# A change to a kernel

A Trainium2 kernel in Tile. Each change is traced through the code before it is run; then its result is given, and at the end why.

## The inputs

From the reference program:

~~~python
D_MODEL = 2048
BATCH = 1
SEQ = 128
DEPTH = 1
DEC_BATCH = 1
DEC_SEQ = 128
PAST_LEN = 128
GRID_W = 64
HEAD_DIM = 128
A_HEADS = 8
A_KV_HEADS = 2
A_GROUP = A_HEADS // A_KV_HEADS
A_WINDOW = 128
BLOCK = 128
B_HEADS = 8
NA_ROWS_MAX = 8
NA_COLS = 16
D_FF = 4 * D_MODEL
ROPE_THETA = 10000.0
EPS = 1e-6
NEG = -1e30
Q_BLOCK = 128
A_Q = A_HEADS * HEAD_DIM
A_KV = A_KV_HEADS * HEAD_DIM
B_QKV = B_HEADS * HEAD_DIM
SPLIT_POINTS = (A_Q, A_Q + A_KV, A_Q + 2 * A_KV, A_Q + 2 * A_KV + B_QKV,
                A_Q + 2 * A_KV + 2 * B_QKV, A_Q + 2 * A_KV + 3 * B_QKV,
                A_Q + 2 * A_KV + 3 * B_QKV + D_MODEL)
IN_WIDTH = A_Q + 2 * A_KV + 3 * B_QKV + 2 * D_MODEL
SCALE = HEAD_DIM ** -0.5
kernel_name = "hybrid_dit_window_gqa_natten_prefix_step"
_drawn_inputs = setup_inputs
def setup_inputs(seed: int = 0) -> dict:
    key = jax.random.key(seed)
    ks = jax.random.split(key, 24)
    f32 = jnp.float32
    def nrm(k, shape, scale):
        return jax.random.normal(k, shape, f32) * scale
    return {
        "x_prompt": nrm(ks[0], (BATCH, SEQ, D_MODEL), 1.0),
        "x_sample": nrm(ks[1], (DEC_BATCH, DEC_SEQ, D_MODEL), 1.0),
        "cache_a_k": nrm(ks[2], (DEC_BATCH, DEPTH, PAST_LEN, A_KV_HEADS, HEAD_DIM), 1.0),
        "cache_a_v": nrm(ks[3], (DEC_BATCH, DEPTH, PAST_LEN, A_KV_HEADS, HEAD_DIM), 1.0),
        "cache_b_k": nrm(ks[4], (DEC_BATCH, DEPTH, PAST_LEN, B_HEADS, HEAD_DIM), 1.0),
        "cache_b_v": nrm(ks[5], (DEC_BATCH, DEPTH, PAST_LEN, B_HEADS, HEAD_DIM), 1.0),
        "c": nrm(ks[6], (DEC_BATCH, D_MODEL), 1.0),
        "c_ctx": nrm(ks[7], (D_MODEL,), 1.0),
        "norm1_w": 1.0 + nrm(ks[8], (DEPTH, D_MODEL), 0.01),
        "norm2_w": 1.0 + nrm(ks[9], (DEPTH, D_MODEL), 0.01),
        "w_ada": nrm(ks[10], (DEPTH, D_MODEL, 6 * D_MODEL), D_MODEL ** -0.5),
        "b_ada": nrm(ks[11], (DEPTH, 6 * D_MODEL), 0.01),
        "w_in": nrm(ks[12], (DEPTH, D_MODEL, IN_WIDTH), D_MODEL ** -0.5),
        "q_norm_a": 1.0 + nrm(ks[13], (DEPTH, HEAD_DIM), 0.01),
        "k_norm_a": 1.0 + nrm(ks[14], (DEPTH, HEAD_DIM), 0.01),
        "q_norm_b": 1.0 + nrm(ks[15], (DEPTH, HEAD_DIM), 0.01),
        "k_norm_b": 1.0 + nrm(ks[16], (DEPTH, HEAD_DIM), 0.01),
        "sink_a": nrm(ks[17], (DEPTH, A_HEADS), 0.5),
        "rpb_b": nrm(ks[18], (DEPTH, B_HEADS, 2 * NA_ROWS_MAX - 1, 2 * NA_COLS - 1), 0.1),
        "w_br_a": nrm(ks[19], (DEPTH, A_Q, D_MODEL), A_Q ** -0.5),
        "w_br_b": nrm(ks[20], (DEPTH, B_QKV, D_MODEL), B_QKV ** -0.5),
        "w_out": nrm(ks[21], (DEPTH, D_MODEL, D_MODEL), D_MODEL ** -0.5),
        "w_up": nrm(ks[22], (DEPTH, D_MODEL, D_FF), D_MODEL ** -0.5),
        "w_down": nrm(ks[23], (DEPTH, D_FF, D_MODEL), D_FF ** -0.5),
    }
def setup_inputs(seed=0):
    import zlib
    import numpy as np
    out = dict(_drawn_inputs(seed))
    spreads = {}
    factors = {'cache_a_k': 2.736,
     'norm1_w': 6.395,
     'norm2_w': 32.191,
     'b_ada': 3.235,
     'q_norm_a': 8.0,
     'k_norm_a': 5.731,
     'q_norm_b': 8.0,
     'k_norm_b': 5.521,
     'sink_a': 8.0,
     'rpb_b': 8.0,
     'cache_a_v': 8.0,
     'cache_b_k': 8.0,
     'cache_b_v': 8.0}
    for name, (base, spread) in spreads.items():
        noise = np.random.default_rng([zlib.crc32(name.encode()), seed]).standard_normal(out[name].shape)
        drawn = base * np.exp(spread * noise) if base else spread * noise
        out[name] = __import__('jax').numpy.asarray(drawn.astype(out[name].dtype))
    for name, factor in factors.items():
        out[name] = (out[name] * factor).astype(out[name].dtype)
    return out
~~~

## The kernel

This version passes the check below.

~~~python
from contextlib import ExitStack
import numpy as np
import concourse.bass as bass
import concourse.tile as tile
from concourse import mybir
from concourse._compat import with_exitstack
from concourse.masks import make_identity
F32 = mybir.dt.float32
F32R = mybir.dt.float32r
AF = mybir.ActivationFunctionType
OP = mybir.AluOpType
AX = mybir.AxisListType
P = 128
D = 2048
KC = D // P
HD = 128
NH = 8
GRID_W = 64
NA_COLS = 16
DFF = 8192
EPS = 1e-6
NEG = -1e30
SCALE = HD ** -0.5
RAW = 5
GEN = 37
LA = 4
G1_AT, G1_GAP, G1_KIND = 110, 2, "P"
SS_AT, SS_GAP = 72, 3.7
G2_KIND = "V"
START_AT = (1, 2, 3, 4)
COL = {"qA": 0, "kvA": 1024, "qB": 1536, "kB": 2560, "vB": 3584, "gA": 4608, "gB": 6656}
@with_exitstack
def tile_hybrid_step(ctx: ExitStack, tc: tile.TileContext, a):
    nc = tc.nc
    ctx.enter_context(tc.manual_schedule())
    cp = ctx.enter_context(tc.tile_pool(name="consts", bufs=1))
    rawp = ctx.enter_context(tc.tile_pool(name="raw", bufs=RAW))
    gp = ctx.enter_context(tc.tile_pool(name="gen", bufs=GEN))
    sp = ctx.enter_context(tc.tile_pool(name="small", bufs=6))
    pacc = ctx.enter_context(tc.tile_pool(name="pacc", bufs=4, space=bass.MemoryType.PSUM))
    paux = ctx.enter_context(tc.tile_pool(name="paux", bufs=4, space=bass.MemoryType.PSUM))
    act, dve, pe, pool, sync = nc.scalar, nc.vector, nc.tensor, nc.gpsimd, nc.sync
    def G(name, dt=F32):
        return gp.tile([P, 1024], dt, name=name, tag="g")
    def SM(n, name):
        return sp.tile([P, 32], F32, name=name, tag="s", bufs=24)[:, :n]
    def bank(name, pool_=None):
        return (pool_ or paux).tile([P, 512], F32, name=name, tag="b")
    def copy(out, in_):
        act.activation(out, in_, AF.Copy)
    def split(hi, lo, full):
        copy(hi, full)
        dve.tensor_tensor(lo, full, hi.bitcast(F32), op=OP.subtract)
    ident = cp.tile([P, P], F32, name="ident")
    make_identity(nc, ident)
    xin = [a["x_prompt"][0], a["x_sample"][0]]
    xs = [[G(f"x{s}{h}") for h in range(2)] for s in range(2)]
    def load_xs(s):
        for h in range(2):
            sync.dma_start(xs[s][h], xin[s][:, 1024 * h:1024 * h + 1024])
    load_xs(0)
    rows1 = cp.tile([P, P], F32, name="rows1")
    rows2 = cp.tile([32, P], F32, name="rows2")
    sync.dma_start(rows1[0:16, :], a["c_ctx"].rearrange("(k p) -> k p", p=P))
    sync.dma_start(rows1[16:32, :], a["c"][0].rearrange("(k p) -> k p", p=P))
    sync.dma_start(rows1[32:128, :], a["b_ada"][0].rearrange("(k p) -> k p", p=P))
    sync.dma_start(rows2[0:16, :], a["norm1_w"][0].rearrange("(k p) -> k p", p=P))
    sync.dma_start(rows2[16:32, :], a["norm2_w"][0].rearrange("(k p) -> k p", p=P))
    load_xs(1)
    pw = cp.tile([P, 64], F32, name="pw")
    pool.memset(pw, -0.5)
    def rsqrt(out, in_, add):
        n = in_.shape[-1]
        t = SM(n, "rs")
        pool.tensor_scalar(t, in_, add, None, op0=OP.add)
        pool.tensor_tensor(out, t, pw[:, :n], op=OP.pow)
    sel = cp.tile([P, 2], F32, name="sel")
    dve.tensor_reduce(sel, ident.rearrange("p (j m) -> p m j", m=32)[:, 0:2, :], axis=AX.X, op=OP.add)
    sel2 = cp.tile([P, 2, P], F32R, name="sel2")
    for s in range(2):
        dve.tensor_copy(sel2[:, s, :], sel[:, s:s + 1].to_broadcast([P, P]))
    ones = cp.tile([P, P], F32R, name="ones")
    dve.tensor_scalar(ones, ident, 0.0, 1.0, op0=OP.mult, op1=OP.add)
    rx = []
    def stats(s):
        ss, ms, r = SM(2, "ss"), SM(1, "ms"), SM(1, "r")
        act.activation(G("junk"), xs[s][0], AF.Square, accum_out=ss[:, 0:1])
        sq = G("junk")
        dve.tensor_tensor(sq, xs[s][1], xs[s][1], op=OP.mult)
        dve.tensor_reduce(ss[:, 1:2], sq, axis=AX.X, op=OP.add)
        dve.tensor_scalar(ms, ss[:, 0:1], ss[:, 1:2], 1.0 / D, op0=OP.add, op1=OP.mult)
        rsqrt(r, ms, EPS)
        rx.append(r)
    stats(0)
    ps = bank("ps_rows")
    pe.transpose(ps[:, 0:128], rows1, ident)
    pe.transpose(ps[:, 128:160], rows2, ident[0:32, 0:32])
    colT = cp.tile([P, 160], F32, name="colT")
    dve.tensor_copy(colT, ps[:, 0:160])
    baT = colT[:, 32:128].rearrange("p (a k) -> p a k", k=KC)
    nwT = colT[:, 128:160].rearrange("p (a k) -> p a k", k=KC)
    sg = SM(32, "sg")
    act.activation(sg, colT[:, 0:32], AF.Sigmoid)
    cpad = cp.tile([P, KC, 32], F32, name="cpad")
    dve.memset(cpad, 0.0)
    dve.tensor_tensor(cpad[:, :, 0:2].rearrange("p k s -> p s k"),
                      colT[:, 0:32].rearrange("p (s k) -> p s k", s=2),
                      sg.rearrange("p (s k) -> p s k", s=2), op=OP.mult)
    stats(1)
    def raw_tile(src, name):
        t = rawp.tile([P, 4, 512], F32, name=name, tag="raw")
        sync.dma_start(t, src)
        return t
    def wsrc(w, k0, c0):
        return w[k0 * P:(k0 + 4) * P, c0:c0 + 512].rearrange("(k p) n -> p k n", p=P)
    wsteps = []
    cal = {}
    def at(i, fn):
        cal.setdefault(i, []).append(fn)
    pre = {}
    def add_w(src, mm, key, parts=None):
        box = {}
        for half in range(2):
            wsteps.append({"src": src, "half": half, "mm": mm, "box": box, "key": key, "i": len(wsteps), "parts": parts})
    def prep(st):
        box, half = st["box"], st["half"]
        if half == 0:
            box["raw"] = rawp.tile([P, 2048], F32, name="wraw", tag="raw")
            nk = 2 if st["parts"] else 4
            sync.dma_start(box["raw"].rearrange("p (k n) -> p k n", k=nk), st["src"])
        hi, lo = (t.rearrange("p (k n) -> p k n", k=2) for t in (G("wH", F32R), G("wL", F32R)))
        if st["parts"]:
            full = box["raw"].rearrange("p (k h n) -> p k h n", k=2, h=2)[:, :, half, :]
        else:
            full = box["raw"].rearrange("p (k n) -> p k n", k=4)[:, 2 * half:2 * half + 2, :]
        split(hi, lo, full)
        st["hl"] = (hi, lo)
    prep_next = [0]
    def prep_to(end):
        while prep_next[0] < min(len(wsteps), end):
            prep(wsteps[prep_next[0]])
            prep_next[0] += 1
    def run(la):
        for st in wsteps:
            for j in sorted(j for j in pre if j <= st["i"]):
                for fn in pre.pop(j):
                    fn()
            prep_to(st["i"] + la + 1)
            st["mm"](st)
            st["hl"] = None
            for fn in cal.pop(st["i"], []):
                fn()
    def mm3(acc, stat, st, first, last, order=(0, 1)):
        wh, wl = st["hl"]
        for k in range(2):
            kk = 2 * st["half"] + k
            for tb in order:
                sh, sl = stat(kk, tb)
                f, l = first and k == 0, last and k == 1
                pe.matmul(acc[tb], sh, wh[:, k, :], start=f, stop=False)
                pe.matmul(acc[tb], sh, wl[:, k, :], start=False, stop=False)
                pe.matmul(acc[tb], sl, wh[:, k, :], start=False, stop=l)
    w_ada = a["w_ada"][0]
    def ada_load(box, part, c0, kq, pair):
        t = rawp.tile([P, 2048], F32, name="araw", tag="raw")
        k0 = 4 * kq * P
        if pair:
            w = w_ada[k0:k0 + 4 * P, part * D:(part + 2) * D].rearrange("(k p) (w n) -> p k w n", p=P, w=2)
            for w2 in range(2):
                sync.dma_start(t.rearrange("p (k w n) -> p k w n", k=4, w=2)[:, :, w2, :], w[:, :, w2, c0:c0 + 256])
        else:
            sync.dma_start(t.rearrange("p (k n) -> p k n", k=4), wsrc(w_ada, 4 * kq, part * D + c0))
        box[kq] = t.rearrange("p (k n) -> p k n", k=4)
    def ada_mm(box, kq):
        raw = box.pop(kq)
        if kq == 0:
            box["ps"] = bank("ps_ada")
        for j in range(4):
            pe.matmul(box["ps"][32 * j:32 * j + 32, :], cpad[:, 4 * kq + j, :], raw[:, j, :],
                      start=kq == 0, stop=kq == 3, tile_position=(0, 32 * j))
    def ada_evac(box):
        box["S"] = sp.tile([P, 512], F32, name="S", tag="S", bufs=2)
        copy(box["S"], box.pop("ps"))
    mod = {}
    def ada_cols(box, nsub, c):
        if nsub not in mod:
            mod[nsub] = (cp.tile([P, KC, 2], F32, name=f"shT{nsub}"), cp.tile([P, KC, 2], F32, name=f"scT{nsub}"))
        shT, scT = mod[nsub]
        ps = bank("ps_sel")
        for i in range(4):
            pe.matmul(ps[:, 2 * i:2 * i + 2], box["S"][:, i * P:(i + 1) * P], sel, start=True, stop=True)
        k2 = slice(2 * c, 2 * c + 2)
        pv = ps[:, 0:8].rearrange("p (w k s) -> p w k s", w=2, s=2)
        for w, dst in ((1, scT), (0, shT)):
            b = baT[:, 3 * nsub + w, k2].unsqueeze(2).to_broadcast([P, 2, 2])
            dve.tensor_tensor(dst[:, k2, :], pv[:, w], b, op=OP.add)
        dve.scalar_tensor_tensor(scT[:, k2, :], scT[:, k2, :], 1.0,
                                 nwT[:, nsub, k2].unsqueeze(2).to_broadcast([P, 2, 2]), op0=OP.add, op1=OP.mult)
    hH, hL = [None] * 4, [None] * 4
    def make_h(c):
        shT, scT = mod[0]
        g = c // 2
        if c % 2 == 0:
            hH[g], hL[g] = (G(f"h{x}{g}", F32R).rearrange("p (k s t) -> p k s t", k=4, s=2) for x in "HL")
        for k in range(2):
            for s in range(2):
                kk, kg = 2 * c + k, 2 * (c % 2) + k
                v = xnT[g][:, kg, s, :]
                if s:
                    dve.tensor_scalar(v, v, scT[:, kk, s:s + 1], shT[:, kk, s:s + 1], op0=OP.mult, op1=OP.add)
                else:
                    act.activation(v, v, AF.Identity, scale=scT[:, kk, s:s + 1], bias=shT[:, kk, s:s + 1])
        k2 = slice(2 * (c % 2), 2 * (c % 2) + 2)
        split(hH[g][:, k2], hL[g][:, k2], xnT[g][:, k2])
    def h_stat(g):
        return lambda kk, tb: (hH[g][:, kk, tb, :], hL[g][:, kk, tb, :])
    xnT = [G(f"xnT{g}").rearrange("p (k s t) -> p k s t", k=4, s=2) for g in range(4)]
    def x_T(s, gs):
        for g in gs:
            xg = xs[s][g // 2][:, 512 * (g % 2):512 * (g % 2) + 512]
            if g % 2:
                act.activation(xg, xg, AF.Copy, scale=rx[s])
            else:
                dve.tensor_scalar(xg, xg, rx[s], None, op0=OP.mult)
            ps = bank("ps_xn")
            for k in range(4):
                pe.transpose(ps[:, k * P:(k + 1) * P], xg[:, k * P:(k + 1) * P], ident)
            psv = ps.rearrange("p (k t) -> p k t", k=4)
            if g % 2:
                copy(xnT[g][:, :, s, :], psv)
            else:
                dve.tensor_copy(xnT[g][:, :, s, :], psv)
    w_in = a["w_in"][0]
    first_units = [("qA", 0), ("qA", 1), ("kvA", 0), ("qB", 0), ("qB", 1), ("kB", 0), ("kB", 1), ("vB", 0)]
    late_units = [("vB", 1)]
    units = {}
    def start_tile(n, c):
        def mm(st):
            u = first_units[2 * n + st["half"]]
            acc = [bank("acc", pacc) for _ in range(2)]
            wh, wl = st["hl"]
            g = c // 2
            for k in range(2):
                kg = 2 * (c % 2) + k
                for tb in range(2):
                    sh, sl = hH[g][:, kg, tb, :], hL[g][:, kg, tb, :]
                    pe.matmul(acc[tb], sh, wh[:, k, :], start=k == 0, stop=False)
                    pe.matmul(acc[tb], sh, wl[:, k, :], start=False, stop=False)
                    pe.matmul(acc[tb], sl, wh[:, k, :], start=False, stop=k == 1)
            if c == 0:
                units[u] = G(f"u_{u[0]}{u[1]}").rearrange("p (s n) -> p s n", s=2)
            for tb in range(2):
                if c == 0:
                    copy(units[u][:, tb, :], acc[tb])
                else:
                    dve.tensor_tensor(units[u][:, tb, :], units[u][:, tb, :], acc[tb], op=OP.add)
        add_w(w_in[2 * c * P:(2 * c + 2) * P, 1024 * n:1024 * n + 1024].rearrange("(k p) n -> p k n", p=P), mm,
              (first_units[2 * n], first_units[2 * n + 1]), parts=True)
    def pre_at(i, fn):
        pre.setdefault(i, []).append(fn)
    def chain(box, c):
        ada_evac(box)
        ada_cols(box, 0, c)
        make_h(c)
    first = []
    for c in range(8):
        box = {}
        for kq in range(4):
            i = 8 * (c - 1) + START_AT[kq]
            if c:
                pre_at(max(i - 2, 1), lambda box=box, c=c, kq=kq: ada_load(box, 0, 256 * c, kq, True))
                at(i, lambda box=box, kq=kq: ada_mm(box, kq))
            else:
                first.append(lambda box=box, kq=kq: ada_mm(box, kq))
                ada_load(box, 0, 0, kq, True)
        if c:
            at(8 * (c - 1) + START_AT[3], lambda box=box, c=c: ada_evac(box))
            at(8 * (c - 1) + START_AT[3] + 1, lambda box=box, c=c: (ada_cols(box, 0, c), make_h(c)))
        else:
            first.insert(0, lambda: x_T(0, range(4)))
            first.insert(2, lambda: x_T(1, [0]))
            for g in range(1, 4):
                at(g, lambda g=g: x_T(1, [g]))
            first.append(lambda box=box, c=c: chain(box, c))
            for f in first[:-1]:
                pre_at(0, f)
            pre_at(0, first[-1])
    for c in range(8):
        for n in range(4):
            start_tile(n, c)
    def unit(w, c0, ktiles, stat, evac, key, order="both"):
        box = {}
        n = len(ktiles)
        for j, k0 in enumerate(ktiles):
            def mm(st, j=j):
                if j == 0 and st["half"] == 0:
                    box["acc"] = [bank("acc", pacc) for _ in range(2)]
                mm3(box["acc"], stat(j), st, j == 0 and st["half"] == 0, j == n - 1 and st["half"] == 1)
                if j == n - 1 and st["half"] == 1:
                    evac(box["acc"])
            add_w(wsrc(w, k0, c0), mm, key)
    def unit_raw(u):
        def evac(acc):
            units[u] = G(f"u_{u[0]}{u[1]}").rearrange("p (s n) -> p s n", s=2)
            for tb in range(2):
                copy(units[u][:, tb, :], acc[tb])
        return evac
    for u in late_units:
        unit(w_in, COL[u[0]] + 512 * u[1], [0, 4, 8, 12], h_stat, unit_raw(u), u)
    gates = {}
    sig_from = [10 ** 9]
    def unit_gate(u):
        def evac(acc):
            gates[u] = G(f"g_{u[0]}{u[1]}").rearrange("p (s n) -> p s n", s=2)
            for tb in range(2):
                act.activation(gates[u][:, tb, :], acc[tb], AF.Sigmoid if u in direct else AF.Copy)
        return evac
    direct = {("gA", 1), ("gA", 2), ("gA", 3)}
    for u in [("gB", n) for n in range(4)] + [("gA", n) for n in range(4)]:
        unit(w_in, COL[u[0]] + 512 * u[1], [0, 4, 8, 12], h_stat, unit_gate(u), u)
    def end_of(key):
        last = [st["i"] for st in wsteps if st["key"] == key]
        if not last:
            last = [st["i"] for st in wsteps if isinstance(st["key"][0], tuple) and st["key"][st["half"]] == key]
        return max(last)
    K2 = {}
    def load_consts():
        K2["rc"] = cp.tile([P, 2, 4, 32], F32, name="rope")
        sync.dma_start(K2["rc"].rearrange("p a b c -> p (a b c)"), a["rope"])
        wb = cp.tile([P, 4, HD], F32, name="wb")
        for n, name in enumerate(("q_norm_a", "k_norm_a", "q_norm_b", "k_norm_b")):
            sync.dma_start(wb[:, n, :], a[name][0].partition_broadcast(P))
        dve.tensor_scalar(wb, wb, float(HD) ** 0.5, None, op0=OP.mult)
        K2["wb"] = {"qA": wb[:, 0, :], "kvA": wb[:, 1, :], "qB": wb[:, 2, :], "kB": wb[:, 3, :]}
        sk = cp.tile([P, 2, NH], F32, name="sink")
        sync.dma_start(sk[:, 0, :], a["sink_a"][0].partition_broadcast(P))
        dve.tensor_scalar(sk[:, 1, :], sk[:, 0, :], -1.0, None, op0=OP.mult)
        K2["sink"], K2["nsink"] = sk[:, 0, :], sk[:, 1, :]
        ca = G("cacheA").rearrange("p (a h d) -> p a h d", a=4, h=2)
        sync.dma_start(ca[:, 0], a["cache_a_k"][0, 0])
        sync.dma_start(ca[:, 1], a["cache_a_v"][0, 0])
        cbk, cbv = (G(n).rearrange("p (h d) -> p h d", h=NH) for n in ("cbk", "cbv"))
        sync.dma_start(cbk, a["cache_b_k"][0, 0])
        sync.dma_start(cbv, a["cache_b_v"][0, 0])
        K2["ca"], K2["cbk"], K2["cbv"] = ca, cbk, cbv
    def load_bias():
        rev = G("rev").rearrange("p (h r c) -> p h r c", h=NH, r=2)
        rpb = a["rpb_b"]
        nr, ncol = rpb.shape[2], rpb.shape[3]
        for r in range(2):
            for r2 in range(2):
                off = rpb.offset + (r2 - r + nr // 2) * ncol + ncol // 2 - (GRID_W - 1)
                src = bass.AP(tensor=rpb.tensor, offset=off, ap=[[1, GRID_W], [nr * ncol, NH], [1, GRID_W]])
                sync.dma_start(rev[r * GRID_W:(r + 1) * GRID_W, :, r2, :], src)
        J = cp.tile([P, P], F32, name="J")
        pool.memset(J, 0.0)
        for r in range(2):
            pool.affine_select(J, J, [[1, P]], OP.not_equal, 1.0, base=1 - GRID_W - 2 * GRID_W * r, channel_multiplier=1)
        K2["rev"], K2["J"] = rev.rearrange("p h r c -> p (h r c)"), J
    def turn_bias():
        bias = G("bias").rearrange("p (h r c) -> p h r c", h=NH, r=2)
        for i in range(2):
            ps = bank("ps_bias")
            pe.matmul(ps, K2["J"], K2["rev"][:, i * 512:(i + 1) * 512], start=True, stop=True)
            copy(bias[:, 4 * i:4 * i + 4].rearrange("p h r c -> p (h r c)"), ps)
        del K2["rev"]
        for r in range(2):
            q = slice(r * GRID_W, (r + 1) * GRID_W)
            for r2 in range(2):
                n = GRID_W - NA_COLS
                v = bias[q, :, r2, 0:n]
                pool.affine_select(v, v, [[0, NH], [1, n]], OP.is_ge, NEG, base=NA_COLS // 2, channel_multiplier=-1)
                v = bias[q, :, r2, NA_COLS:]
                pool.affine_select(v, v, [[0, NH], [-1, n]], OP.is_ge, NEG, base=NA_COLS // 2 - 1 - NA_COLS,
                                   channel_multiplier=1)
        K2["bias"] = bias.rearrange("p h r c -> p h (r c)")
    def cache_T():
        ca, cbk = K2["ca"], K2["cbk"]
        ps = bank("ps_cT")
        for h in range(2):
            pe.transpose(ps[:, h * P:(h + 1) * P], ca[:, 0, h, :], ident)
        copy(ca[:, 2:4].rearrange("p a h d -> p (a h d)")[:, 0:256], ps[:, 0:256])
        K2["kTcA"] = ca[:, 2]
        t = G("kTcB").rearrange("p (h d) -> p h d", h=NH)
        for g in range(2):
            ps = bank("ps_cT")
            for h in range(4):
                pe.transpose(ps[:, h * P:(h + 1) * P], cbk[:, 4 * g + h, :], ident)
            copy(t[:, 4 * g:4 * g + 4, :].rearrange("p h d -> p (h d)"), ps)
        K2["kTcB"] = t
    at(44, load_consts)
    at(46, load_bias)
    at(56, turn_bias)
    at(54, cache_T)
    T = {}
    def qk_post(u, nh):
        name = u[0]
        raw = units[u]
        x4 = raw.rearrange("p s (h d) -> p s h d", d=HD)[:, :, 0:nh, :]
        sq = G("sq").rearrange("p (s h d) -> p s h d", s=2, d=HD)[:, :, 0:nh, :]
        for s in range(2):
            act.activation(sq[:, s].rearrange("p h d -> p (h d)"), raw[:, s, 0:nh * HD], AF.Square)
        ssq, r = SM(2 * nh, "ssq"), SM(2 * nh, "rq")
        dve.tensor_reduce(ssq.rearrange("p (s h) -> p s h", s=2), sq, axis=AX.X, op=OP.add)
        rsqrt(r, ssq, HD * EPS)
        w = K2["wb"][name]
        for s in range(2):
            for h in range(nh):
                dve.scalar_tensor_tensor(x4[:, s, h, :], x4[:, s, h, :], r[:, s * nh + h:s * nh + h + 1], w,
                                         op0=OP.mult, op1=OP.mult)
        if name in ("qA", "kvA"):
            rc = K2["rc"]
            y = x4[:, 1].rearrange("p h (b c) -> p h b c", c=32)
            t2 = sq[:, 0].rearrange("p h (b c) -> p h b c", c=32)
            for h in range(nh):
                dve.tensor_tensor(t2[:, h, 0::2, :], y[:, h, 1::2, :], rc[:, 1, 0::2, :], op=OP.mult)
                dve.tensor_tensor(t2[:, h, 1::2, :], y[:, h, 0::2, :], rc[:, 1, 1::2, :], op=OP.mult)
            cosb = rc[:, 0].rearrange("p b c -> p (b c)").unsqueeze(1).to_broadcast([P, nh, HD])
            dve.tensor_tensor(x4[:, 1], x4[:, 1], cosb, op=OP.mult)
            dve.tensor_tensor(x4[:, 1], x4[:, 1], sq[:, 0], op=OP.add)
        if name == "kvA":
            pool.dma_start(a["new_a_k"][0, 0].rearrange("t h d -> t (h d)"), raw[:, 0, 0:256])
            pool.dma_start(a["new_a_v"][0, 0].rearrange("t h d -> t (h d)"), raw[:, 0, 256:512])
        if name == "kB":
            pool.dma_start(a["new_b_k"][0, 0, :, 4 * u[1]:4 * u[1] + 4, :].rearrange("t h d -> t (h d)"), raw[:, 0, :])
    def qk_T(u, nh):
        x4 = units[u].rearrange("p s (h d) -> p s h d", d=HD)
        t = G(f"T_{u[0]}{u[1]}").rearrange("p (s h d) -> p s h d", s=2, d=HD)
        for s in range(2):
            ps = bank("ps_qT")
            for h in range(nh):
                pe.transpose(ps[:, h * P:(h + 1) * P], x4[:, s, h, :], ident)
            copy(t[:, s, 0:nh, :].rearrange("p h d -> p (h d)"), ps[:, 0:nh * P])
        T[u] = t
    def v_out(u):
        pool.dma_start(a["new_b_v"][0, 0, :, 4 * u[1]:4 * u[1] + 4, :].rearrange("t h d -> t (h d)"), units[u][:, 0, :])
    e0 = end_of(("vB", 0))
    post_at = {("kvA", 0): e0 - 4, ("qA", 0): e0 - 2, ("qA", 1): e0 + 1, ("kB", 0): e0 + 4, ("qB", 0): e0 + 7,
               ("kB", 1): e0 + 10, ("qB", 1): e0 + 13}
    for u, nh in ((("kvA", 0), 2), (("qA", 0), 4), (("qA", 1), 4), (("kB", 0), 4), (("qB", 0), 4), (("kB", 1), 4), (("qB", 1), 4)):
        e = post_at[u]
        at(e, lambda u=u, nh=nh: qk_post(u, nh))
        at(e + 5, lambda u=u, nh=nh: qk_T(u, nh))
    for n in range(2):
        at(end_of(("vB", n)), lambda n=n: v_out(("vB", n)))
    oH, oL = {}, {}
    def att_job(mix, s, g):
        st = {}
        nb = 1 + s
        nk = P * nb
        def kT(h, b):
            if mix == "A":
                return T["kvA", 0][:, s, g, :] if b == 0 else K2["kTcA"][:, g, :]
            return T["kB", g][:, s, h, :] if b == 0 else K2["kTcB"][:, 4 * g + h, :]
        def v(h, b):
            if mix == "A":
                return units["kvA", 0][:, s, 256 + g * P:256 + (g + 1) * P] if b == 0 else K2["ca"][:, 1, g, :]
            return units["vB", g][:, s, h * P:(h + 1) * P] if b == 0 else K2["cbv"][:, 4 * g + h, :]
        def scores():
            q = T["q" + mix, g]
            st["S"] = []
            for i in range(nb):
                st["S"].append(bank("ps_S"))
            hb = 4 // nb
            for h in range(4):
                for b in range(nb):
                    o = ((h % hb) * nb + b) * P
                    pe.matmul(st["S"][h // hb][:, o:o + P], q[:, s, h, :], kT(h, b), start=True, stop=True)
            prob = st["P"] = G("prob").rearrange("p (h k) -> p h k", h=4)
            mx, nm, den = SM(4, "mx"), SM(4, "nm"), SM(4, "den")
            sv = [x.rearrange("p (h k) -> p h k", h=hb) for x in st["S"]]
            if mix == "B" and s == 1:
                for i in range(nb):
                    hs = slice(i * hb, (i + 1) * hb)
                    dve.scalar_tensor_tensor(prob[:, hs, 0:P], sv[i][:, :, 0:P], SCALE,
                                             K2["bias"][:, 4 * g + i * hb:4 * g + (i + 1) * hb, :], op0=OP.mult, op1=OP.add)
                    act.activation(prob[:, hs, P:2 * P], sv[i][:, :, P:2 * P], AF.Copy, scale=SCALE)
                dve.tensor_reduce(mx, prob[:, :, 0:nk], axis=AX.X, op=OP.max)
                dve.tensor_scalar(nm, mx, -1.0, None, op0=OP.mult)
                for h in range(4):
                    act.activation(prob[:, h, 0:nk], prob[:, h, 0:nk], AF.Exp, bias=nm[:, h:h + 1], accum_out=den[:, h:h + 1])
            else:
                for i in range(nb):
                    dve.tensor_reduce(mx[:, i * hb:(i + 1) * hb], sv[i], axis=AX.X, op=OP.max)
                if mix == "A":
                    dve.scalar_tensor_tensor(nm, mx, -SCALE, K2["nsink"][:, 4 * g:4 * g + 4], op0=OP.mult, op1=OP.min)
                else:
                    dve.tensor_scalar(nm, mx, -SCALE, None, op0=OP.mult)
                for h in range(4):
                    act.activation(prob[:, h, 0:nk], sv[h // hb][:, h % hb, :], AF.Exp, bias=nm[:, h:h + 1], scale=SCALE,
                                   accum_out=den[:, h:h + 1])
            if mix == "A":
                es = SM(4, "es")
                dve.tensor_tensor(es, nm, K2["sink"][:, 4 * g:4 * g + 4], op=OP.add)
                act.activation(es, es, AF.Exp)
                dve.tensor_tensor(den, den, es, op=OP.add)
            rd = SM(4, "rd")
            dve.reciprocal(rd, den)
            for h in range(4):
                dve.tensor_scalar(prob[:, h, 0:nk], prob[:, h, 0:nk], rd[:, h:h + 1], None, op0=OP.mult)
        def probs_T():
            st["PT"] = G("probT").rearrange("p (b h q) -> p b h q", b=2, h=4)
            for b in range(nb):
                ps = bank("ps_PT")
                for h in range(4):
                    pe.transpose(ps[:, h * P:(h + 1) * P], st["P"][:, h, b * P:(b + 1) * P], ident)
                copy(st["PT"][:, b].rearrange("p h q -> p (h q)"), ps)
        def values():
            ps = bank("ps_o")
            if mix == "A":
                for b in range(nb):
                    pe.matmul(ps, v(0, b), st["PT"][:, b].rearrange("p h q -> p (h q)"), start=b == 0, stop=b == nb - 1)
            else:
                for h in range(4):
                    for b in range(nb):
                        pe.matmul(ps[:, h * P:(h + 1) * P], v(h, b), st["PT"][:, b, h, :], start=b == 0, stop=b == nb - 1)
            if (mix, g) not in oH:
                oH[mix, g], oL[mix, g] = (G(f"o{x}{mix}{g}", F32R).rearrange("p (h s q) -> p h s q", h=4, s=2) for x in "HL")
            psv = ps.rearrange("p (h q) -> p h q", h=4)
            copy(oH[mix, g][:, :, s, :], psv)
            dve.tensor_tensor(oL[mix, g][:, :, s, :], psv, oH[mix, g][:, :, s, :].bitcast(F32), op=OP.subtract)
        return scores, probs_T, values
    t0 = post_at["qA", 0] + 7
    jobs = [("A", 0, 0), ("A", 1, 0), ("A", 0, 1), ("A", 1, 1), ("B", 0, 0), ("B", 1, 0), ("B", 0, 1), ("B", 1, 1)]
    for n, (mix, s, g) in enumerate(jobs):
        if mix == "A":
            t = max(t0 + 5 * n, post_at["qA", g] + 7)
        else:
            t = max(t0 + 5 * n, end_of(("vB", g)) + 2, post_at["qB", g] + 7)
        f = att_job(mix, s, g)
        at(t, f[0])
        at(t + 4, f[1])
        at(t + 6, f[2])
        att_end = t + 6
    def sigmoids():
        for u in gates:
            if u not in direct:
                t = gates[u].rearrange("p s n -> p (s n)")
                act.activation(t, t, AF.Sigmoid)
    sig_at = end_of(("gA", 0)) + 2
    assert att_end < sig_at
    at(sig_at, sigmoids)
    mH, mL = [None] * 4, [None] * 4
    mt = {}
    def tT(src, hi, lo):
        for s in range(2):
            ps = bank("ps_T")
            for k in range(4):
                pe.transpose(ps[:, k * P:(k + 1) * P], src[:, s, k * P:(k + 1) * P], ident)
            psv = ps.rearrange("p (k t) -> p k t", k=4)
            copy(hi[:, :, s, :], psv)
            dve.tensor_tensor(lo[:, :, s, :], psv, hi[:, :, s, :].bitcast(F32), op=OP.subtract)
    def HL(name):
        return [G(name + x, F32R).rearrange("p (k s t) -> p k s t", k=4, s=2) for x in "HL"]
    def br_unit(n):
        def evac_a(acc):
            for s in range(2):
                dve.tensor_tensor(gates["gA", n][:, s, :], gates["gA", n][:, s, :], acc[s], op=OP.mult)
        def evac_b(acc):
            gb = gates.pop(("gB", n))
            ga = gates.pop(("gA", n))
            for s in range(2):
                dve.tensor_tensor(gb[:, s, :], gb[:, s, :], acc[s], op=OP.mult)
                dve.tensor_tensor(ga[:, s, :], ga[:, s, :], gb[:, s, :], op=OP.add)
            mt[n] = ga
        def stat(mix):
            return lambda j: (lambda kk, tb: (oH[mix, j][:, kk, tb, :], oL[mix, j][:, kk, tb, :]))
        unit(a["w_br_a"][0], 512 * n, [0, 4], stat("A"), evac_a, ("ya", n))
        unit(a["w_br_b"][0], 512 * n, [0, 4], stat("B"), evac_b, ("yb", n))
        def trans():
            mH[n], mL[n] = HL(f"m{n}")
            tT(mt.pop(n), mH[n], mL[n])
        at(end_of(("yb", n)) + 2, trans)
    br0 = len(wsteps)
    for n in range(4):
        br_unit(n)
    x1 = {}
    gbc = {}
    def load_x(n):
        x1[n] = G(f"x1_{n}").rearrange("p (s n) -> p s n", s=2)
        for s in range(2):
            sync.dma_start(x1[n][:, s, :], xin[s][:, n * 512:(n + 1) * 512])
    ssq2 = cp.tile([P, 2, 4], F32, name="ssq2")
    def resid(which, acc, n, s):
        t = sp.tile([P, 512], F32, name="t", tag="S", bufs=2)
        dve.tensor_tensor(t, gbc[which, n][:, s, :], acc, op=OP.mult)
        dve.tensor_tensor(x1[n][:, s, :], x1[n][:, s, :], t, op=OP.add)
    def square_sum(n, s):
        t = sp.tile([P, 512], F32, name="t", tag="S", bufs=2)
        act.activation(t, x1[n][:, s, :], AF.Square, accum_out=ssq2[:, s, n:n + 1])
    def m_stat(j):
        return lambda kk, tb: (mH[j][:, kk, tb, :], mL[j][:, kk, tb, :])
    for n in range(4):
        at(br0 + 8 * n, lambda n=n: load_x(n))
    h2 = {}
    def out_unit(n):
        def evac(acc):
            for s in range(2):
                resid("g1", acc[s], n, s)
                square_sum(n, s)
        unit(a["w_out"][0], 512 * n, [0, 4, 8, 12], m_stat, evac, ("out", n))
    def split_unit(w, c0, stat, evac_s, key, mid):
        box = {"hl": []}
        tiles = [{} for _ in range(4)]
        def pass_s(s, at_k):
            for j in range(8):
                st = box["hl"][j]
                for k in range(2):
                    kk = 2 * (j % 2) + k
                    sh, sl = stat(j // 2)(kk, s)
                    pe.matmul(box["acc"][s], sh, st[0][:, k, :], start=j == 0 and k == 0, stop=False)
                    pe.matmul(box["acc"][s], sh, st[1][:, k, :], start=False, stop=False)
                    pe.matmul(box["acc"][s], sl, st[0][:, k, :], start=False, stop=j == 7 and k == 1)
                for fn in at_k.get(j, []):
                    fn()
            evac_s(box["acc"][s], s)
        for j in range(4):
            def mm(st, j=j):
                jj = 2 * j + st["half"]
                if jj == 0:
                    box["acc"] = [bank("acc", pacc) for _ in range(2)]
                box["hl"].append(st["hl"])
                stt = st["hl"]
                for k in range(2):
                    kk = 2 * st["half"] + k
                    sh, sl = stat(j)(kk, 0)
                    pe.matmul(box["acc"][0], sh, stt[0][:, k, :], start=jj == 0 and k == 0, stop=False)
                    pe.matmul(box["acc"][0], sh, stt[1][:, k, :], start=False, stop=False)
                    pe.matmul(box["acc"][0], sl, stt[0][:, k, :], start=False, stop=jj == 7 and k == 1)
                for fn in mid.get((0, jj), []):
                    fn()
                if jj == 7:
                    evac_s(box["acc"][0], 0)
                    pass_s(1, {i: mid.get((1, i), []) for i in range(8)})
                    box.clear()
            add_w(wsrc(w, 4 * j, c0), mm, key)
    for n in range(3):
        out_unit(n)
    h2f, h2H, h2L = {}, {}, {}
    def norm2(s):
        sst, ms, r = SM(1, "ss"), SM(1, "ms"), SM(1, "r")
        dve.tensor_reduce(sst, ssq2[:, s, :], axis=AX.X, op=OP.add)
        dve.tensor_scalar(ms, sst, 1.0 / D, None, op0=OP.mult)
        rsqrt(r, ms, EPS)
        for n in range(4):
            if n not in h2f:
                h2f[n] = G(f"h2f{n}").rearrange("p (s n) -> p s n", s=2)
            dve.tensor_scalar(h2f[n][:, s, :], x1[n][:, s, :], r, None, op0=OP.mult)
    def norm2_T(s):
        shT, scT = mod[1]
        for g in range(4):
            if g not in h2H:
                h2H[g], h2L[g] = HL(f"h2{g}")
            ps = bank("ps_h2")
            for k in range(4):
                pe.transpose(ps[:, k * P:(k + 1) * P], h2f[g][:, s, k * P:(k + 1) * P], ident)
            full = h2f[g][:, s, :].rearrange("p (k t) -> p k t", k=4)
            for k in range(4):
                kk = 4 * g + k
                if k % 2:
                    act.activation(full[:, k, :], ps[:, k * P:(k + 1) * P], AF.Identity,
                                   scale=scT[:, kk, s:s + 1], bias=shT[:, kk, s:s + 1])
                else:
                    dve.tensor_scalar(full[:, k, :], ps[:, k * P:(k + 1) * P], scT[:, kk, s:s + 1], shT[:, kk, s:s + 1],
                                      op0=OP.mult, op1=OP.add)
            split(h2H[g][:, :, s, :], h2L[g][:, :, s, :], full)
    def evac_out3(acc, s):
        resid("g1", acc, 3, s)
        square_sum(3, s)
        norm2(s)
    split_unit(a["w_out"][0], 512 * 3, m_stat, evac_out3, ("out", 3), {(1, 3): [lambda: norm2_T(0)]})
    aH, aL = {}, {}
    up_r = {}
    def h2_stat(j):
        return lambda kk, tb: (h2H[j][:, kk, tb, :], h2L[j][:, kk, tb, :])
    def up_evac(n, acc, s):
        if n not in up_r:
            up_r[n] = G(f"up{n}").rearrange("p (s n) -> p s n", s=2)
        act.activation(up_r[n][:, s, :], acc, AF.Relu)
        act.activation(up_r[n][:, s, :], up_r[n][:, s, :], AF.Square)
    def up_T(n):
        aH[n], aL[n] = HL(f"a{n}")
        tT(up_r.pop(n), aH[n], aL[n])
    def up_unit(n):
        w, c0 = a["w_up"][0], 512 * n
        if n == 0:
            split_unit(w, c0, h2_stat, lambda acc, s: up_evac(0, acc, s), ("up", 0), {(0, 3): [lambda: norm2_T(1)]})
        else:
            unit(w, c0, [0, 4, 8, 12], h2_stat,
                 lambda acc: [up_evac(n, acc[s], s) for s in range(2)], ("up", n))
        at(end_of(("up", n)) + 2, lambda: up_T(n))
    def down_unit(p, n):
        def evac(acc):
            for s in range(2):
                resid("g2", acc[s], n, s)
                if p == 3:
                    out = a["y_prompt"] if s == 0 else a["y_sample"]
                    sync.dma_start(out[0][:, n * 512:(n + 1) * 512], x1[n][:, s, :])
        def stat(j):
            return lambda kk, tb: (aH[4 * p + j][:, kk, tb, :], aL[4 * p + j][:, kk, tb, :])
        unit(a["w_down"][0], 512 * n, [16 * p + 4 * j for j in range(4)], stat, evac, ("down", p, n))
    up_unit(0)
    for n in range(1, 4):
        up_unit(n)
    for p in range(4):
        if p < 3:
            up_unit(4 * p + 4)
        for n in range(4):
            down_unit(p, n)
        if p < 3:
            for n in range(4 * p + 5, 4 * p + 8):
                up_unit(n)
    def ex(i, fn):
        extra.setdefault(i, []).append(fn)
    extra = {}
    def spread(h, n):
        hi, lo = G("SH", F32R)[:, 0:512 * n], G("SL", F32R)[:, 0:512 * n]
        split(hi, lo, h)
        return hi, lo
    def gate_pe(box, part, n):
        t = G("gS")
        pool.memset(t[:, 512:], 0.0)
        pool.dma_start(t[0:2, 512:], a["b_ada"][0, part * D + n * 512:part * D + (n + 1) * 512].partition_broadcast(2))
        dve.tensor_tensor(t[:, 0:512], box.pop("ps"), t[:, 512:], op=OP.add)
        box["hl"] = spread(t[:, 0:512], 1)
    def gate_bc(which, n, box, kind):
        gbc[which, n] = G(f"{which}_{n}").rearrange("p (s n) -> p s n", s=2)
        for s in range(2):
            ps = bank("ps_g")
            for i, t in enumerate(box["hl"]):
                if kind == "P":
                    pe.matmul(ps, sel2[:, s, :], t, start=i == 0, stop=i == 1)
                else:
                    pe.matmul(ps, ones, t[:, 512 * s:512 * s + 512], start=i == 0, stop=i == 1)
            copy(gbc[which, n][:, s, :], ps)
    def gate_init(box, part, n):
        box["acc"] = G("gacc").rearrange("p (s n) -> p s n", s=2)
        pool.memset(box["acc"], 0.0)
        for s in range(2):
            pool.dma_start(box["acc"][0:1, s, :], a["b_ada"][:, part * D + n * 512:part * D + (n + 1) * 512])
    def gate_dve(box, kq, half):
        for j in (2 * half, 2 * half + 1):
            for s in range(2):
                dve.scalar_tensor_tensor(box["acc"][:, s, :], box[kq][:, j, :], cpad[:, 4 * kq + j, s:s + 1],
                                         box["acc"][:, s, :], op0=OP.mult, op1=OP.add)
    def sched_gate(which, part, i0, gap, kind):
        for n in range(4):
            box = {}
            if kind == "V":
                ex(i0 + 4 * n * gap - 2, lambda box=box, n=n: gate_init(box, part, n))
            for kq in range(4):
                i = i0 + (4 * n + kq) * gap
                pre_at(i - 3, lambda box=box, n=n, kq=kq: ada_load(box, part, 512 * n, kq, False))
                if kind == "P":
                    ex(i, lambda box=box, kq=kq: ada_mm(box, kq))
                else:
                    ex(i, lambda box=box, kq=kq: gate_dve(box, kq, 0))
                    ex(i + 1, lambda box=box, kq=kq: (gate_dve(box, kq, 1), box.pop(kq)))
            if kind == "P":
                ex(i, lambda box=box, n=n: gate_pe(box, part, n))
            else:
                ex(i + 2, lambda box=box: box.update(hl=spread(box.pop("acc").rearrange("p s n -> p (s n)"), 2)))
            ex(i + 3, lambda n=n, box=box: gate_bc(which, n, box, kind))
        return i + 3
    end = sched_gate("g1", 2, G1_AT, G1_GAP, G1_KIND)
    assert end <= br0 + 32, (end, br0)
    for c in range(8):
        box = {}
        for kq in range(4):
            i = SS_AT + int((4 * c + kq) * SS_GAP)
            pre_at(i - 3, lambda box=box, c=c, kq=kq: ada_load(box, 3, 256 * c, kq, True))
            ex(i, lambda box=box, kq=kq: ada_mm(box, kq))
        ex(i, lambda box=box: ada_evac(box))
        ex(i + 1, lambda box=box, c=c: ada_cols(box, 1, c))
    assert i + 1 <= end_of(("out", 2)), (i, end_of(("out", 2)))
    end = sched_gate("g2", 5, end_of(("up", 0)) + 1, 2, G2_KIND)
    assert end <= end_of(("down", 0, 0))
    for i, fns in extra.items():
        cal[i] = fns + cal.get(i, [])
    run(LA)
    assert not cal and not pre, (sorted(cal), sorted(pre))
_INS = ["x_prompt", "x_sample", "cache_a_k", "cache_a_v", "cache_b_k", "cache_b_v", "c", "c_ctx", "norm1_w", "norm2_w",
        "w_ada", "b_ada", "w_in", "q_norm_a", "k_norm_a", "q_norm_b", "k_norm_b", "sink_a", "rpb_b", "w_br_a", "w_br_b",
        "w_out", "w_up", "w_down"]
_OUTS = [("y_prompt", (1, 128, 2048)), ("y_sample", (1, 128, 2048)), ("new_a_k", (1, 1, 128, 2, 128)),
         ("new_a_v", (1, 1, 128, 2, 128)), ("new_b_k", (1, 1, 128, 8, 128)), ("new_b_v", (1, 1, 128, 8, 128))]
def _rope_table():
    n = HD // 4
    pos = np.arange(128)
    inv = np.float32(10000.0) ** (-np.arange(n, dtype=np.float32) / np.float32(n))
    out = np.zeros((128, 2, 4, n), np.float32)
    for i, p in enumerate((pos // GRID_W, pos % GRID_W)):
        ang = p.astype(np.float32)[:, None] * inv
        out[:, 0, 2 * i] = out[:, 0, 2 * i + 1] = np.cos(ang)
        out[:, 1, 2 * i], out[:, 1, 2 * i + 1] = -np.sin(ang), np.sin(ang)
    return out.reshape(128, 2 * HD)
def kernel(**inputs):
    import concourse.bacc as bacc
    from concourse.bass_utils import run_bass_kernel_spmd
    nc = bacc.Bacc("TRN2", target_bir_lowering=False, num_devices=1)
    arrays, aps = {}, {}
    given = {n: np.ascontiguousarray(inputs[n]) for n in _INS}
    given["rope"] = _rope_table()
    for n, v in given.items():
        arrays[f"in_{n}"] = v
        aps[n] = nc.dram_tensor(f"in_{n}", v.shape, mybir.dt.from_np(v.dtype), kind="ExternalInput").ap()
    for n, shape in _OUTS:
        aps[n] = nc.dram_tensor(f"out_{n}", shape, F32, kind="ExternalOutput").ap()
    with tile.TileContext(nc) as tc:
        tile_hybrid_step(tc, aps)
    r = run_bass_kernel_spmd(nc, [arrays], core_ids=[0])
    return tuple(r.results[0][f"out_{n}"] for n, _ in _OUTS)
~~~

## The check

Each version is built for the chip and then run in the instruction-level simulator with its race detector on. The run must end, and the outputs must be finite and agree with the reference within bounds. A version can fail by a data race, a semaphore race, a deadlock, NaN or inf, wrong values, a read of memory that it has not written, or a refusal by the build. The simulator fills memory that was never written with NaN and refuses most reads of bytes that still belong to an earlier tile. Tile gives a tile its slot at its first write; tiles of one tag take their slots in the order in which the code first writes them, while other ready work may be reordered; a deadlock over slots is found when the kernel is built.

## Change 1, to the kernel above

~~~diff
--- before.py
+++ after.py
@@ -26,7 +26,7 @@
 LA = 4
 G1_AT, G1_GAP, G1_KIND = 110, 2, "P"
 SS_AT, SS_GAP = 72, 3.7
-G2_KIND = "V"
+G2_KIND, G2_GAP = "V", 6
 START_AT = (1, 2, 3, 4)
 COL = {"qA": 0, "kvA": 1024, "qB": 1536, "kB": 2560, "vB": 3584, "gA": 4608, "gB": 6656}
 @with_exitstack
@@ -689,11 +689,20 @@
             unit(w, c0, [0, 4, 8, 12], h2_stat,
                  lambda acc: [up_evac(n, acc[s], s) for s in range(2)], ("up", n))
         at(end_of(("up", n)) + 2, lambda: up_T(n))
+    dsum = {}
     def down_unit(p, n):
         def evac(acc):
+            if p == 0:
+                dsum[n] = G(f"dsum{n}").rearrange("p (s n) -> p s n", s=2)
             for s in range(2):
-                resid("g2", acc[s], n, s)
+                d = dsum[n][:, s, :]
+                if p == 0:
+                    copy(d, acc[s])
+                else:
+                    dve.tensor_tensor(d, d, acc[s], op=OP.add)
                 if p == 3:
+                    dve.tensor_tensor(d, d, gbc["g2", n][:, s, :], op=OP.mult)
+                    dve.tensor_tensor(x1[n][:, s, :], x1[n][:, s, :], d, op=OP.add)
                     out = a["y_prompt"] if s == 0 else a["y_sample"]
                     sync.dma_start(out[0][:, n * 512:(n + 1) * 512], x1[n][:, s, :])
         def stat(j):
@@ -773,8 +782,8 @@
         ex(i, lambda box=box: ada_evac(box))
         ex(i + 1, lambda box=box, c=c: ada_cols(box, 1, c))
     assert i + 1 <= end_of(("out", 2)), (i, end_of(("out", 2)))
-    end = sched_gate("g2", 5, end_of(("up", 0)) + 1, 2, G2_KIND)
-    assert end <= end_of(("down", 0, 0))
+    end = sched_gate("g2", 5, end_of(("up", 2)), G2_GAP, G2_KIND)
+    assert end <= end_of(("down", 2, 3))
     for i, fns in extra.items():
         cal[i] = fns + cal.get(i, [])
     run(LA)
~~~

### Trace

1. The diff, hunk by hunk.
- `G2_KIND, G2_GAP = "V", 6`: the g2 gate calendar gets gap 6.
- `down_unit`: four `dsum{n}` tiles of tag "g" (37 slots) take the sums. The g2 multiply and the `x1` add move to `p == 3`.
- `sched_gate("g2", ...)`: starts at `end_of(("up", 2))` and the assert bound moves to `end_of(("down", 2, 3))`. Tags "g" and "raw", bank tag "b" of `paux`, and the calendar are touched.

2. Step numbers. Start tiles are 0..63, vB1 64..71, gates 72..135, branches 136..167, out 0..2 168..191, out 3 192..199. Up 0 is 200..207, up 1 208..215, up 2 216..223, up 3 224..231, and up 4 232..239. Down p=0 is 240..271 and up 5..7 272..295. Up 8 is 296..303, down p=1 304..335, up 9..11 336..359, up 12 360..367, down p=2 368..399, up 13..15 400..423, down p=3 424..455.

3. Gate calendar. `i0` = 223, and `i` = 223 + 6(4n+kq). For n=0, `gate_init` is at 221, the loads start at 220, the spread is at 243 and `gate_bc` at 244. For n=1 `gate_bc` is at 268, for n=2 at 292. For n=3, init is at 293, the last `kq` at 313, the spread at 315 and `gate_bc` at 316. `end` = 316 is no more than 399, so the assert holds. The first read of `gbc["g2", 0]` is the evacuation at step 431, after its writer.

4. Does the arithmetic hold? At p=0 `copy(d, acc[s])` writes each half of `dsum[n]` before any add reads it, at 247, 255, 263 and 271. At p=1..3 the add reads one PSUM input and one SBUF input on the vector engine, all fp32. At p=3 the sum times the gate is added to `x1`, which equals the sum of four gated parts apart from rounding. Values stand, and each operand is legal.

5. Raw slots. An ada tile lives from `i-3` to `i+1`, and the gap is 6, so only one is held at a time. That is less pressure than gap 2 gave. This closes on `pre_at(i - 3, ...)`.

6. How do "g" slots come free? `xs`, `units` and `T` keep their Python references to the end and exceed 37 together, so release follows the last access. In the passing code at step 199, live tiles are 16 held weight tiles, 8 prepared ahead, 8 m tiles, 4 x1 and 1 g1, which makes 37, and `norm2(0)` then asks for 4 more. That works because the queued `pass_s(1)` matmuls free weights without needing `h2f`. So a program-order count above 37 is not itself fatal. The question is whether the PE queue can reach the matmuls that free a slot.

7. Non-weight tiles in down p=0, step 264: x1 4, h2 8, a0..a3 8, a4 2, `dsum` 3, g2 1, `gacc` 1 = 27. Weights prepared are 10, so the total is 37. It fits.

8. Step 298: x1 4, h2 8, a4..a7 8, `dsum` 4, g2 3, `gacc` 1 = 28. With 10 weights that is 38. Preparing step 302 needs one slot more than exists, but the matmuls of step 298 read tiles already written and free two. This is a stall and no cycle.

9. Step 305, `up_T(8)`: `up_r[8]` was written at 303, so its transposes can run, and the PE then reaches the matmuls of 306, which free weights. After it the non-weight set is x1 4, h2 8, a4..a7 8, a8 2, `dsum` 4, g2 3, `gacc` 1 = 30. Seven slots remain for weights.

10. Ordinary steps with seven slots. `prep` of step j needs the matmuls of step j-3 done. Its place in the code is before those of step j-4. Nothing of PE work lies between in steps such as 306..314, since the "V" gate uses the vector engine. So the matmuls of j-4 and j-3 go ahead and the weights rotate.

11. Step 315. `prep_to(320)` prepares step 319. The matmuls of 315 and 316 can both run, because `cal(315)` holds no PE instruction. Weights left are those of 317, 318 and 319, which is 6 tiles. Total 30 + 6 = 36.

12. Then `cal(315)` runs `spread(box.pop("acc")..., 2)`: `hi, lo = G("SH", F32R)..., G("SL", F32R)...`. `copy(hi, full)` takes slot 37 for SH. The subtract is the first write of SL and needs a 38th. Which tile can be freed?
- `gacc` is read by that very subtract, so it stays.
- SH is read by it and by `gate_bc`.
- x1, `dsum` and g2 0..2 are read at p=3. h2 is read by up 9..15.
- a4..a7 are read by down(1,2) and down(1,3). a8 is read by down p=2.
- Weights of 317..319 are read by their own matmuls.

13. Can the matmuls of 317 run? On the PE they follow `cal(316)`, which is `gate_bc("g2", 3)`. Its matmul with `i == 1` reads `box["hl"][1]`, which is SL. So SL waits for a slot, the nearest slot waits for the matmuls of 317, those stand behind `gate_bc` on the PE, and `gate_bc` waits for SL. That is a cycle. The Trainium skill's page on TensorE ("TensorE: Matmul & The Clock Gate") says matmuls start and complete in program order and only weight loads are pulled ahead.

14. Could the first writes take another order? Tiles of one tag are first written in code order, so SL cannot go ahead of the weights of 318 or 319. The kernel opens `tc.manual_schedule()`, so the matmuls of 317 are taken to stay behind `gate_bc` in the PE stream. How that call treats ready work is not printed. If it moved the matmuls of 317 forward, the cycle would open.

15. Was the slack there before? The old last spread was at 240: x1 4, h2 8, a 8, `up_r` 1, g2 3, `gacc`, SH and SL = 27, plus 8 weights = 35. No `dsum` existed, so the tightness is new.

16. Weighing. Values, assert, raw slots and operand rules close. The slot cycle at steps 315 to 317 depends only on counts and the PE order, and the build would find it before anything runs. The forecast is a slot deadlock. The remaining doubt is whether the scheduler may issue later PE matmuls before `gate_bc`.

Verdict before the run: it deadlocks (chance of passing: 17 in 100).

### Result

The version deadlocked.

~~~text
DeadlockException: Deadlock detected!
Tile SL_8163 (needed by I-8165, InstTensorTensor from kernel.py::53) is waiting for a slot of tag 'g' of pool 'gen' (bufs=37); all of that tag's slots are held by SH_8162, a4H_6597, a4L_6598, a5H_7420, a5L_7421, a6H_7593, a6L_7594, a7H_7783, a7L_7784, a8H_7954, a8L_7955, dsum0_6738, dsum1_6897, dsum2_7050, dsum3_7218, g2_0_6675, g2_1_7155, g2_2_7671, gacc_7696, h20H_5605, h20L_5606, h21H_5618, h21L_5619, h22H_5631, h22L_5632, h23H_5644, h23L_5645, wH_8104, wH_8126, wH_8146, wL_8105, wL_8127, wL_8147, x1_0_4221, x1_1_4421, x1_2_4601, x1_3_4795.
Tile wraw_8349 (needed by I-8350, InstDMACopy from kernel.py::130) is waiting for a slot of tag 'raw' of pool 'raw' (bufs=5); all of that tag's slots are held by wraw_8166, wraw_8209, wraw_8245, wraw_8281, wraw_8315.
If the tiles on a line above must be live at the same time, raise bufs= for their tag or give some of them another tag.
  line 818, in kernel: with tile.TileContext(nc) as tc:
~~~

## Trying a fix

Steps 12 and 13 found it: SL_8163 is the refused 38th tile, and the 37 holders include SH_8162, gacc_7696, six weight tiles and a8H_7954, a8L_7955. The `sched_gate` start `end_of(("up", 2))` set it off; the last spread must precede `up_T(8)` at 305.

~~~diff
--- before.py
+++ after.py
@@ -783,5 +783,5 @@
         ex(i + 1, lambda box=box, c=c: ada_cols(box, 1, c))
     assert i + 1 <= end_of(("out", 2)), (i, end_of(("out", 2)))
-    end = sched_gate("g2", 5, end_of(("up", 2)), G2_GAP, G2_KIND)
+    end = sched_gate("g2", 5, end_of(("up", 0)) + 1, G2_GAP, G2_KIND)
     assert end <= end_of(("down", 2, 3))
     for i, fns in extra.items():
~~~

With start 208 and gap 6, the last spread is at 300 and `gate_bc` at 301. At 300 the non-weight tiles are 28, plus SH and SL 30; six weight tiles make 36. At 305 the set has four g2 tiles in place of three and `gacc`, so its count is unchanged. Spreads at 228, 252 and 276 have more slack. The risk is a tight count in down p=2, where 30 non-weight tiles leave seven slots, as in p=1. Chance of passing: 88 in 100.

The patched version passed the check.

The pass confirms that start 208 with gap 6 builds and computes correctly; it was not run on a chip. It does not prove each count. The patch cures the fault and keeps gap 6 and `dsum`, but gives up the later start and the gates' overlap with steps 302 to 316. "must precede `up_T(8)`" is too strong: a spread placed after down p=1 has freed a4..a7 and before `up_T(12)` has room by count too. No other place shows the fault.

## Why change 1 failed

Where the tensor queue keeps the code's order, as under `tc.manual_schedule()` here, a temporary whose reader sits on the tensor queue needs its slots without help from any matmul behind that reader. The rule comes from the code's order, which the tensor queue kept here under `tc.manual_schedule()`, and the message. Before the change the last spread was at 240 with no `dsum`, and needed 33 slots with the three weight pairs that must stay; the trace's 35 counts four. The raw line follows from the stop: later weight loads wait behind the stopped splits.

On a chip. The build stops while the instructions are being ordered, so no program exists and nothing reaches a chip.

The trace in hindsight. The forecast was right, and by the true cause. Steps 11 to 13 decided it.

Step 6 is false in "`xs`, `units` and `T` keep their Python references to the end and exceed 37 together": 4 + 9 + 7 is 20. Its conclusion that release follows the last access still holds: the 37 holders in the message name no tile of these three, and the count of step 12 rests on it.

Step 14 left open what `tc.manual_schedule()`, whose effect is not printed, does with ready work; the result shows that 317's matmuls did not go ahead. The patched version keeps that order and moves the last spread to where 36 slots are enough.

To carry over. When a change adds long-lived tiles to a shared tag or moves a two-tile temporary, add up the live slots at that temporary's second first-write. Count as held every prefetched tile whose matmul stands behind the temporary's reader in the tensor queue.
